# A change to a kernel

A Trainium2 kernel in raw Bass. Each change is traced through the code before it is run; then its result is given, and at the end why.

## The inputs

From the reference program:

~~~python
D_MODEL = 2048
BATCH = 1
SEQ = 256
DEPTH = 2
DEC_BATCH = 1
DEC_SEQ = 64
PAST_LEN = 256
CHUNK = 64
N_A = (DEPTH + 1) // 2
N_C = DEPTH // 2
EPS = 1e-6
RET_HEADS = 8
RET_DK = 128
RET_DV = 128
RET_WIDTH = RET_HEADS * RET_DV
POOL_WINDOWS = (2, 4, 8, 16)
POOL_GROUPS = 4
POOL_WIDTH = D_MODEL // 2
POOL_GROUP_DIM = POOL_WIDTH // POOL_GROUPS
POOL_BUF = max(POOL_WINDOWS) - 1
IN_A = 2 * RET_HEADS * RET_DK + 2 * RET_WIDTH + POOL_WIDTH
ML_HEADS = 8
ML_DK = 128
ML_DV = 256
ML_QK = ML_HEADS * ML_DK
ML_V = ML_HEADS * ML_DV
ML_CONV = 4
IN_C = 2 * ML_QK + 2 * ML_V + 2 * ML_HEADS
D_FF = 5632
FFN_CONV = 3
kernel_name = 'streaming_retention_pool_mlstm_convffn'
_drawn_inputs = setup_inputs
def setup_inputs(seed: int = 0) -> dict:
    key = jax.random.key(seed)
    ks = iter(jax.random.split(key, 40))
    nrm = lambda shape, scale: scale * jax.random.normal(next(ks), shape, jnp.float32)
    return {
        'x_prompt': nrm((BATCH, SEQ, D_MODEL), 1.0),
        'x_sample': nrm((DEC_BATCH, DEC_SEQ, D_MODEL), 1.0),
        'state_ret': nrm((N_A, DEC_BATCH, RET_HEADS, RET_DK, RET_DV), 0.3),
        'cache_pool': nrm((N_A, DEC_BATCH, POOL_BUF, POOL_WIDTH), 1.0),
        'state_mlstm_C': nrm((N_C, DEC_BATCH, ML_HEADS, ML_DK, ML_DV), 0.3),
        'state_mlstm_n': nrm((N_C, DEC_BATCH, ML_HEADS, ML_DK), 0.3),
        'state_mlstm_m': nrm((N_C, DEC_BATCH, ML_HEADS), 1.0),
        'cache_mlstm_conv': nrm((N_C, DEC_BATCH, ML_CONV - 1, 2 * ML_QK), 1.0),
        'cache_ffn_conv': nrm((DEPTH, DEC_BATCH, FFN_CONV - 1, D_FF), 1.0),
        'norm_mix': 1.0 + nrm((DEPTH, D_MODEL), 0.02),
        'norm_ffn': 1.0 + nrm((DEPTH, D_MODEL), 0.02),
        'norm_final': 1.0 + nrm((D_MODEL,), 0.02),
        'w_in_a': nrm((N_A, D_MODEL, IN_A), D_MODEL ** -0.5),
        'w_pool': nrm((N_A, POOL_GROUPS, POOL_GROUP_DIM, POOL_GROUP_DIM), POOL_GROUP_DIM ** -0.5),
        'pool_scale': 1.0 + nrm((N_A, POOL_WIDTH), 0.1),
        'w_out_a': nrm((N_A, RET_WIDTH + POOL_WIDTH, D_MODEL), (RET_WIDTH + POOL_WIDTH) ** -0.5),
        'w_in_c': nrm((N_C, D_MODEL, IN_C), D_MODEL ** -0.5),
        'conv_c_w': nrm((N_C, ML_CONV, 2 * ML_QK), 0.5),
        'conv_c_b': nrm((N_C, 2 * ML_QK), 0.01),
        'b_i': nrm((N_C, ML_HEADS), 0.1),
        'b_f': jnp.linspace(3.0, 6.0, ML_HEADS, dtype=jnp.float32)[None, :] + nrm((N_C, ML_HEADS), 0.1),
        'ml_norm': 1.0 + nrm((N_C, ML_V), 0.02),
        'w_out_c': nrm((N_C, ML_V, D_MODEL), ML_V ** -0.5),
        'w_up': nrm((DEPTH, D_MODEL, D_FF), D_MODEL ** -0.5),
        'w_gate': nrm((DEPTH, D_MODEL, D_FF), D_MODEL ** -0.5),
        'ffn_conv_w': nrm((DEPTH, FFN_CONV, D_FF), 0.6),
        'ffn_conv_b': nrm((DEPTH, D_FF), 0.01),
        'w_down': nrm((DEPTH, D_FF, D_MODEL), D_FF ** -0.5),
    }
def setup_inputs(seed=0):
    import zlib
    import numpy as np
    out = dict(_drawn_inputs(seed))
    spreads = {}
    factors = {'norm_final': 2.91, 'ml_norm': 7.11, 'ffn_conv_b': 7.157}
    for name, (base, spread) in spreads.items():
        noise = np.random.default_rng([zlib.crc32(name.encode()), seed]).standard_normal(out[name].shape)
        drawn = base * np.exp(spread * noise) if base else spread * noise
        out[name] = __import__('jax').numpy.asarray(drawn.astype(out[name].dtype))
    for name, factor in factors.items():
        out[name] = (out[name] * factor).astype(out[name].dtype)
    return out
~~~

## The kernel

This version passes the check below. Parts that the changes do not touch are left out, as marked.

~~~python
from contextlib import ExitStack, contextmanager
import numpy as np
import concourse.bass as bass
from concourse import mybir
F32 = mybir.dt.float32
F32R = mybir.dt.float32r
ALU = mybir.AluOpType
ACT = mybir.ActivationFunctionType
P = 128
D_MODEL, SEQ, DEC_SEQ, PAST_LEN = 2048, 256, 64, 256
T = SEQ + DEC_SEQ
HEADS, DK = 8, 128
RET_DV, ML_DV = 128, 256
POOL_WIDTH, POOL_GROUPS, POOL_BUF = 1024, 4, 15
# ... lines 15 to 20 left out
UK, UM = 4, 2
UW = UK * UM * P
WIDE_LO = 512 - T
AHEAD = RING - 1
U_HEADS = 0
# ... lines 26 to 28 left out
FFN_UNITS = FT // UM * 8 + KT // UM * FT // UK
U_ML = U_FFN0 + FFN_UNITS
U_GATES = U_ML + 4
GATE_UNITS = 2
# ... lines 33 to 48 left out
        self.at, self.width = {}, 0
    def add(self, name, width):
        self.at[name] = (self.width, width)
# ... lines 52 to 54 left out
COL = Layout()
for name, width in (("mix0", KT), ("mix1", KT), ("ffn0", KT), ("ffn1", KT), ("final", KT), ("pool_scale", 8),
                    ("conv_c_w", 16 * ML_CONV), ("conv_c_b", 16), ("ml_norm", 16),
                    ("ffn_w0", FT * FFN_CONV), ("ffn_w1", FT * FFN_CONV), ("ffn_b0", FT), ("ffn_b1", FT),
                    ("conv_hist", 16 * 3), ("pool_hist", 8 * POOL_BUF), ("ffn_hist0", FT * 2), ("ffn_hist1", FT * 2),
# ... lines 60 to 69 stand in the diff
    def inc(self, ins):
        ins.then_inc(self.sem, 1)
        self.n += 1
# ... lines 73 to 76 left out
def counted(engine, trips, per):
    for c, k in per:
        assert c.i is None
        c.base, c.n = c.base + c.n, 0
    with engine.Fori(0, trips) as i:
        for c, k in per:
            c.i, c.per = i, k
        yield i
    for c, k in per:
        assert c.n == k, (c.sem, c.n, k)
        c.base, c.n, c.i, c.per = c.base + k * trips, 0, None, 0
class Unit:
    def __init__(self, first, i=None, per=0):
        assert per % RING == 0
        self.first, self.i, self.per = first, i, per
# ... lines 92 to 94 left out
    def number(self, add=0):
        return self.first + add if self.i is None else self.i * self.per + (self.first + add)
    def turn(self, scale, add):
        known = self.first // RING * scale + add
        return known if self.i is None else self.i * (self.per // RING * scale) + known
# ... lines 100 to 102 left out
def trunk_kernel(nc, x_in, weights, w_pool_in, cols_in, consts_in, ret_tables_in, ret_state_in, ml_state_in,
                 y_out, ret_out, pool_out, c_out, m_out, conv_out, ffn_out, m_scratch):
    with ExitStack() as ctx:
        def sb(name, width, dt=F32, parts=P):
# ... lines 107 to 114 left out
        con = sb("con", CON.width)
# ... lines 116 to 119 left out
        WORK = 11240
        work = sb("work", WORK)
        used = [0]
        HALF = T // 2
        def piece(width, restart=False):
            if restart:
                used[0] = 0
            at = used[0]
            used[0] += width
            assert used[0] <= WORK, used
            return work[:, at:at + width]
        EXT = POOL_BUF + SEQ + POOL_BUF + DEC_SEQ
        SC = SEQ + P + DEC_SEQ
        w_pool = piece(2048, restart=True)
        sin_r = piece(T)
# ... lines 135 to 148 stand in the diff
        pooled = piece(2 * T)
        pool_rows = piece(8 * 2 * POOL_BUF)
        QE = 3 + SEQ + 3 + DEC_SEQ
        QW = QE - 3
        TP = 3 * P
# ... lines 154 to 169 left out
        blocks_kv, h_t = piece(2 * TP), vm_pad
# ... lines 171 to 180 left out
        left, left_t = piece(4 * P), piece(4 * P)
        left_blocks, left_t_blocks = (v.rearrange("p (m b t) -> p m b t", m=4, b=4) for v in (left, left_t))
        sq_last, z = piece(2 * T), piece(KT * T)
        sq_before = low_gate
        def y_piece(ap, g):
# ... lines 186 to 193 stand in the diff
        h_rows = h_t.rearrange("p (e n s a) -> p e n s a", e=2, n=3, s=4)
        def part(b):
            return slice(b * 32, (b + 1) * 32)
        def tiles_of(s):
            return slice(0, 3 - s // 2)
        def two(ap, width=T):
# ... lines 200 to 214 left out
        ident, ones = con[:, CON["ident"]:CON["ident"] + P], con[:, CON["ones"]:CON["ones"] + P]
        eps, eps4 = con[:, CON["eps"]:CON["eps"] + 1], con[:, CON["eps4"]:CON["eps4"] + 1]
        late = con[:, CON["late"]:CON["late"] + SEQ]
# ... lines 218 to 220 left out
        ab = ctx.enter_context(nc.psum_tensor("ab", [P, 4, 512], F32))
# ... lines 222 to 230 left out
        def sems(text):
            return [sem(name) for name in text.split()]
# ... lines 233 to 235 left out
        zeros_ready, first_a_hi, first_w_hi, first_a, first_w = sems(
            "zeros_ready first_a_hi first_w_hi first_a first_w")
        mix_loaded, cols_loaded, con_loaded, w_pool_loaded, ret_table_loaded, ret_s0_loaded, c_loaded = sems(
            "mix_loaded cols_loaded con_loaded w_pool_loaded ret_table_loaded ret_s0_loaded c_loaded")
        ret_stored, c_stored, y_stored, rows_stored = sems("ret_stored c_stored y_stored rows_stored")
        hi_ready, lo_ready, unit_used, pair_taken = sems("hi_ready lo_ready unit_used pair_taken")
        a_hi_ready, a_ready, sq_done, pool_step = sems("a_hi_ready a_ready sq_done pool_step")
        norm_sum, norm_std, rt_ready = sems("norm_sum norm_std rt_ready")
        first_squares, first_sum, last_added, last_squares, z_ready, rt_half = sems(
            "first_squares first_sum last_added last_squares z_ready rt_half")
# ... lines 246 to 252 stand in the diff
        conv_ready, up_ready, f_ready, gelu_ready, up_hi = sems("conv_ready up_ready f_ready gelu_ready up_hi")
        gates_dve, gates_act, gates_turned, gates_tok = sems(
            "gates_dve gates_act gates_turned gates_tok")
# ... lines 256 to 263 stand in the diff
            "h_ready h_turned o_tanh_ready ml_y ml_y_hi ml_b_ready")
        y_ready, y_ready_pool = sems("y_ready y_ready_pool")
        gate_scaled, left_summed, left_turned, left_placed, left_added, squares_before = sems(
# ... lines 267 to 276 left out
        def _(sp):
# ... lines 278 to 292 left out
            for k in range(UK):
                part = slice(k * UM * P, (k + 1) * UM * P)
# ... lines 295 to 303 left out
            sp.dma_start(con[:], consts_in).then_inc(con_loaded, 16)
            load(Unit(5))
            sp.dma_start(ret_table, ret_tables_in[0]).then_inc(ret_table_loaded, 16)
# ... lines 307 to 322 left out
            first = U_HEADS + HEADS * 8 + 8
# ... lines 324 to 372 left out
        def _(pool):
# ... lines 374 to 400 left out
        def _(pe):
# ... lines 402 to 421 left out
            def wide_quad(u, q, quads, act, taken, group, apart=False, fresh=None, out=left_bank):
# ... lines 423 to 465 left out
                late = fresh is not None and q == quads - 2
# ... lines 467 to 477 left out
            def first_norm():
                pe.wait_ge(con_loaded, 16)
                pe.wait_ge(first_sum, 1)
                small(ab[:, 0, 0:T], ones, first_sq[:, 0:T]).then_inc(norm_sum, 1)
            def norm(k):
                pe.wait_ge(sq_done, k)
                small(ab[:, 0, 0:T], ones, sq_sum[:]).then_inc(norm_sum, 1)
            def turn(out, src, width, parts=P):
# ... lines 486 to 503 stand in the diff
                small(ab[:, 3, P:SEQ], v_tok[:, P:2 * P], s_t[:, SEQ:SEQ + P], start=False)
                small(ab[:, 3, SEQ:T], v_tok[:, 2 * P:3 * P], s_t[:, SEQ + P:SC], stop=False)
                small(ab[:, 3, SEQ:T], ret_s0, q_dec, start=False)
                small(ab[:, 0, 0:P], k_tok[:, 0:P], v_tok[:, 0:P], stop=False)
                small(ab[:, 0, 0:P], k_tok[:, P:2 * P], v_tok[:, P:2 * P], start=False)
                small(ab[:, 0, P:2 * P], k_tok[:, 2 * P:3 * P], v_tok[:, 2 * P:3 * P])\
                    .then_inc(ret_summed, 1)
            def ret_square_sum(h):
                pe.wait_ge(ret_sq, h + 1)
                small(ab[:, 1, 0:T], ones, o_sq).then_inc(ret_sq_sum, 1)
            def pool_product(j):
                pe.wait_ge(pooled_ready, j + 1)
                pe.wait_ge(b_ready, HEADS + 2 * j)
                for m in range(2):
                    for c in range(2):
                        at = (2 * (POOL_GROUPS - 1 - j) + c) * 2 * P + m * P
                        last = small(ab[:, 2 + m, 0:T], w_pool[:, at:at + P], pooled[:, c * T:(c + 1) * T],
# ... lines 521 to 528 stand in the diff
                    ret_square_sum(h)
# ... lines 530 to 563 left out
            for j in range(8):
                q, kg = divmod(j, 4)
                unit(Unit(8 + j), kg, 4, a, q, q + 1)
                if j == 0:
# ... lines 568 to 574 stand in the diff
                    ret_square_sum(0)
# ... lines 576 to 709 left out
        def _(act):
            def split(u):
                if not u.exists:
                    return
                act.wait_ge(raw_loaded[u.slot], u.turn(16, 16))
# ... lines 715 to 717 left out
                nc.scalar.activation(w_hi[:, at:at + UW], raw[:, at:at + UW], ACT.Copy).then_inc(hi_ready, 1)
# ... lines 719 to 725 left out
            def norm(k):
                act.wait_ge(norm_sum, k + 1)
                nc.scalar.activation(std[:], ab[:, 0, 0:T], ACT.Sqrt, scale=1.0 / D_MODEL, bias=eps)\
                    .then_inc(norm_std, 1)
# ... lines 730 to 735 stand in the diff
                nc.scalar.activation(o_sq, ab[:, 3, 0:T], ACT.Square).then_inc(ret_sq, 1)
            def ret_std_of(h):
                act.wait_ge(ret_sq_sum, h + 1)
                nc.scalar.activation(o_std, ab[:, 1, 0:T], ACT.Sqrt, scale=4.0 / RET_DV, bias=eps4)\
                    .then_inc(ret_std, 1)
            def ret_mix(h):
                act.wait_ge(mix_ready, h + 1)
                act.wait_ge(cols_loaded, 16)
# ... lines 744 to 749 stand in the diff
                if j == 5:
                    ret_std_of(h)
                if j == 7:
                    ret_mix(h)
# ... lines 754 to 786 left out
            for j in range(8):
                split(Unit(8 + AHEAD + j))
# ... lines 789 to 806 stand in the diff
                if j in (8, 11, 15):
# ... lines 808 to 839 left out
            def ffn_upper(g, t):
                act.wait_ge(up_ready, g + 1)
                act.wait_ge(cols_loaded, 16)
                nc.scalar.activation(highs(b, t), two(up), ACT.Copy).then_inc(up_hi, 1)
# ... lines 844 to 848 left out
            def ffn(unit0, pair0, k_norm, g0, weight, next_weight, group):
                for n, (f, k, u0, p0, down_u, down_p) in enumerate(ffn_blocks(unit0, pair0)):
# ... lines 851 to 884 left out
                    else:
                        for m in range(1, 4):
                            for j in range(2 * quads):
                                split(Unit(down_u + AHEAD + 2 * quads * m + j))
                                if j in (1, 2):
# ... lines 890 to 892 left out
                                    else:
                                        act.wait_ge(pair_taken, down_p + done + 1)
# ... lines 895 to 900 left out
                else:
                    act.wait_ge(pair_taken, down_p + KT // UM - 1)
# ... lines 903 to 921 left out
            def qk_tanh_of(h):
# ... lines 923 to 940 stand in the diff
                for s in (0, 2):
                    for f in range(4):
                        last = nc.scalar.activation(h_rows[part(f), :, tiles_of(s), s, :],
                                                    h_blocks[part(s), :, tiles_of(s), f, :], ACT.Copy)
                last.then_inc(h_placed_act, 1)
# ... lines 946 to 953 left out
            def ml_std_of(h):
                act.wait_ge(ml_var, h + 1)
                nc.scalar.activation(m_std, m_std, ACT.Sqrt, scale=4.0).then_inc(ml_std, 1)
            def ml_h(h):
                act.wait_ge(ml_rs, h + 1)
                for n in range(3):
                    last = nc.scalar.activation(h_n[:, n * ML_DV:(n + 1) * ML_DV], ab[:, n, 0:ML_DV], ACT.Copy,
                                                scale=m_rs[:, n:n + 1])
                last.then_inc(h_ready, 1)
            def o_tanh_of(h):
                act.wait_ge(pair_taken, h * 3 + (PR_ML + 3))
                nc.scalar.activation(o_tanh, o_z, ACT.Tanh, scale=0.5).then_inc(o_tanh_ready, 1)
            def ml_upper(h):
                act.wait_ge(ml_y, h + 1)
# ... lines 968 to 972 left out
            def ml_tail(h, j):
# ... lines 974 to 980 left out
                if j == 5:
# ... lines 982 to 989 stand in the diff
                    ml_upper(HEADS - 1)
            def ml_steps(h, j):
                if j == 5:
                    qk_tanh_of(h)
                if j == 6:
                    ml_place_k(h)
                    ml_weights(h)
                if j == 9:
                    ml_place_v(h)
                if j == 11:
                    ml_squares(h)
# ... lines 1001 to 1015 left out
            for j in range(12):
# ... lines 1017 to 1021 left out
                if j == 3:
                    ml_std_of(0)
                if j == 4:
                    ml_h(0)
# ... lines 1026 to 1038 stand in the diff
            for m in range(2):
                act.wait_ge(last_added, m + 1)
# ... lines 1041 to 1045 left out
        def _(dve):
            step = Count(dve_step)
            V = nc.vector
            def own():
                dve.wait_ge(dve_step, step.value())
# ... lines 1051 to 1072 left out
            def used(u_last):
# ... lines 1074 to 1090 left out
            def add_wide_to_x(p, b, units, taken):
# ... lines 1092 to 1095 left out
                V.tensor_tensor(two(tiles(x, p * 2))[:, :, 0:WIDE_LO], lows_of(b),
                                two(tiles(x, p * 2))[:, :, 0:WIDE_LO], ALU.add).then_inc(pair_taken, 1)
                dve.wait_ge(pair_taken, taken)
            half = slice(0, P // 2), slice(P // 2, P)
            def ret_rotated(h, units, cos, sin):
# ... lines 1101 to 1105 left out
                last.then_inc(pair_taken, 1)
                dve.wait_ge(pair_taken, h * 2 + 1)
            def ret_qk(h, units):
                ret_rotated(h, units, cos_r, sin_r)
                V.tensor_tensor(q_t, q_t, q_swap, ALU.add)
                V.tensor_tensor(k_t, k_t, k_swap, ALU.add).then_inc(qk_ready, 1)
                dve.wait_ge(qk_ready, h + 1)
            def first_qk():
                ret_rotated(0, 7, con[:, CON["cos"]:CON["cos"] + T], con[:, CON["sin"]:CON["sin"] + T])
                V.tensor_tensor(q_t, q_t, q_swap, ALU.add)
                V.tensor_tensor(k_t, k_t, k_swap, ALU.add).then_inc(qk_raw, 1)
            def first_qk_scaled():
                dve.wait_ge(qk_raw, 1)
                V.tensor_tensor(q_t, q_t, rt[:], ALU.mult)
                V.tensor_tensor(k_t, k_t, rt[:], ALU.mult).then_inc(qk_ready, 1)
                dve.wait_ge(qk_ready, 1)
            def ret_weigh(h):
                dve.wait_ge(ret_table_loaded, h * 16 + 16)
                dve.wait_ge(ret_scores, h + 1)
                s = ab[:, 2, :]
# ... lines 1126 to 1146 stand in the diff
                        dve.wait_ge(ret_stored, h * 16)
                    V.tensor_copy(s_new[:, 0:RET_DV], ab[:, 0, 0:P])
                    V.scalar_tensor_tensor(s_new[:, RET_DV:2 * RET_DV], ret_s0,
# ... lines 1150 to 1156 stand in the diff
                    own()
                    V.tensor_tensor(mix, mix, o_rs, ALU.mult).then_inc(mix_ready, 1)
                if j == 7:
                    dve.wait_ge(mix_ready, h + 1)
                    dve.wait_ge(mix_hi, h + 1)
                    V.tensor_tensor(low(b, h), mix, high(b, h).bitcast(F32), ALU.subtract)\
                        .then_inc(b_ready, 1)
            def pool_steps(j, units, then=None):
# ... lines 1165 to 1177 left out
                V.tensor_tensor(ext[:, :, s0:EXT], src[:, :, SEQ:T], both(rt[:])[:, :, SEQ:T], ALU.mult)\
                    .then_inc(pair_taken, 1)
                dve.wait_ge(pair_taken, taken)
# ... lines 1181 to 1186 left out
                src, width = ext, EXT
# ... lines 1188 to 1249 left out
            for j in range(8):
                split(Unit(8 + AHEAD + j))
# ... lines 1252 to 1264 stand in the diff
                if j == 4:
                    ret_tail(0, 3, stored=False)
# ... lines 1267 to 1283 stand in the diff
                split(Unit(U_POOL + AHEAD + j))
                ret_tail(HEADS - 1, j)
# ... lines 1286 to 1338 left out
            def ffn_conv(layer, t, g):
# ... lines 1340 to 1342 left out
                for n in range(FFN_CONV):
                    for m in range(2):
# ... lines 1345 to 1348 left out
                        else:
                            if m == 0:
                                own()
                            ins = V.scalar_tensor_tensor(conv[:, m, :], ext[:, m, n:n + GW], w, conv[:, m, :],
# ... lines 1353 to 1482 left out
            ends = slice(SEQ - 1, T, DEC_SEQ)
            def gates(j):
# ... lines 1485 to 1531 left out
                if j == 3:
                    dve.wait_ge(gates_turned, 1)
                    V.tensor_copy(g_tok, ab[:, 0, 0:TP]).then_inc(gates_tok, 1)
            def ml_qk(h, units, b):
# ... lines 1536 to 1541 left out
                V.tensor_tensor(ext[:, :, s0:QE], banks(b)[:, :, SEQ:T], both(rt[:])[:, :, SEQ:T], ALU.mult)\
                    .then_inc(pair_taken, 1)
                dve.wait_ge(pair_taken, h * 3 + (PR_ML + 1))
                rows = conv_rows[:, bass.ds(h * 12, 12)].rearrange("p (m g t) -> p m g t", m=2, g=2)
                for n in range(ML_CONV):
                    for m in range(2):
# ... lines 1548 to 1551 left out
                        else:
                            if m == 0:
                                own()
                            ins = V.scalar_tensor_tensor(z[:, m, :], ext[:, m, n:n + QW], w, z[:, m, :],
# ... lines 1556 to 1562 left out
            def ml_silu(h):
                dve.wait_ge(qk_conv, h + 1)
                dve.wait_ge(qk_tanh_ready, h + 1)
                V.scalar_tensor_tensor(qk, two(qk_tanh, QW), 1.0, qk, ALU.add, ALU.mult).then_inc(qk_silu, 1)
            def ml_turn_k(h):
# ... lines 1568 to 1581 stand in the diff
                dve.wait_ge(m_loaded, h * 16 + 16)
                for n, (dst, src, t) in enumerate(((0, 0, SEQ), (SEQ, P, P), (TP, SEQ, P))):
                    last = V.scalar_tensor_tensor(late_x[:, dst:dst + t], m_b[:, src:src + t], gate_of(n, h),
                                                  late[:, 0:t], ALU.subtract, ALU.max)
# ... lines 1586 to 1593 stand in the diff
                dve.wait_ge(iw_ready, h + 1)
# ... lines 1595 to 1601 stand in the diff
                dve.wait_ge(pair_taken, h * 3 + (PR_ML + 2))
                V.transpose(blocks_kv, vm_pad).then_inc(vm_turned, 1)
            def ml_place_v(h):
                dve.wait_ge(vm_turned, h + 1)
# ... lines 1606 to 1612 stand in the diff
                V.transpose(num_sq, h_n).then_inc(h_turned, 1)
            def ml_place_h(h):
# ... lines 1615 to 1619 left out
                last.then_inc(h_placed, 1)
# ... lines 1621 to 1644 left out
            def ml_rs_of(h):
                dve.wait_ge(ml_std, h + 1)
                V.reciprocal(m_rs, m_std).then_inc(ml_rs, 1)
            def ml_o(h, units, b):
                used(units)
                V.tensor_tensor(two(o_z), banks(b), both(rt[:]), ALU.mult).then_inc(pair_taken, 1)
            def ml_gate(h):
                dve.wait_ge(o_tanh_ready, h + 1)
                dve.wait_ge(h_placed, h + 1)
                dve.wait_ge(h_placed_act, h + 1)
                V.scalar_tensor_tensor(two(o_z), two(o_tanh), 1.0, two(h_t, TP)[:, :, 0:T], ALU.add, ALU.mult)\
                    .then_inc(ml_y, 1)
            def ml_lower(h):
                dve.wait_ge(ml_y, h + 1)
# ... lines 1659 to 1675 left out
            def ml_steps(h, j, first, b):
                if j == 4:
                    ml_qk(h, first + 4, b)
                if j == 5:
                    ml_silu(h)
                    ml_turn_k(h)
                if j == 6:
                    ml_late(h)
                    ml_place_k(h)
# ... lines 1685 to 1691 stand in the diff
                if j == 11:
                    ml_states(h, True)
                    ml_var_of(h)
# ... lines 1695 to 1703 left out
            for j in range(12 + GATE_UNITS):
# ... lines 1705 to 1714 left out
                if j == 4:
                    ml_qk(0, U_ML + 4, 0)
                if j == 5:
                    ml_silu(0)
                    ml_turn_k(0)
# ... lines 1720 to 1729 stand in the diff
                if j == 12:
# ... lines 1731 to 1735 left out
            for j in range(12):
                split(Unit(U_ML + AHEAD + GATE_UNITS + 12 + j))
                if j == 0:
                    ml_o(0, U_ML + GATE_UNITS + 12, 0)
                if j == 2:
                    ml_states(0, False)
# ... lines 1742 to 1756 stand in the diff
                    for j in range(12):
# ... lines 1758 to 1771 stand in the diff
                if j == 2:
# ... lines 1773 to 1795 left out
def shape_constants():
# ... lines 1797 to 1800 left out
    lg = np.log1p(-(2.0 ** (-5.0 - np.arange(HEADS, dtype=np.float64))))
    con = np.zeros((P, CON.width), np.float32)
    def put(name, value, rows=P):
        at, width = CON.at[name]
        con[0:rows, at:at + width] = np.asarray(value).reshape(rows, width)
    put("cos", np.concatenate([np.cos(ang)] * 2))
    put("sin", np.concatenate([np.sin(ang), -np.sin(ang)]))
    s, t = np.arange(P)[:, None], np.arange(SEQ)[None, :]
# ... lines 1809 to 1819 stand in the diff
    put("eps", np.full(P, EPS))
    put("eps4", np.full(P, 4 * EPS))
# ... lines 1822 to 1828 stand in the diff
    return w.reshape(k // (UK * P), UK, P, m // (UM * P), UM * P).transpose(3, 0, 2, 1, 4).reshape(-1, P, UW)
def kernel(**inputs):
# ... lines 1831 to 1840 left out
    turned = w[HEADS * RET_DV:].reshape(POOL_GROUPS, -1, D_MODEL)[::-1].reshape(-1, D_MODEL)
# ... lines 1842 to 1857 left out
    for layer, at in ((0, U_FFN0), (1, U_FFN1)):
        f = 0
        for k in BLOCKS:
            rows = slice(f * P, (f + k) * P)
            gate, up = (units_of(a[n][layer][:, rows]).reshape(k // 2, 4, P, UW) for n in ("w_gate", "w_up"))
# ... lines 1863 to 1879 left out
    def put(name, v, rows=P):
        at, width = COL.at[name]
        cols[0:rows, at:at + width] = v.reshape(rows, width)
# ... lines 1883 to 1899 left out
    con, tables = shape_constants()
# ... lines 1901 to 1928 left out
    return tuple(np.ascontiguousarray(v) for v in out)
~~~

## The check

Each version is built for the chip and then run in the instruction-level simulator with its race detector on. The run must end, and the outputs must be finite and agree with the reference within bounds. A version can fail by a data race, a semaphore race, a deadlock, NaN or inf, wrong values, a read of memory that it has not written, or a refusal by the build. The simulator fills memory that was never written with NaN and refuses most reads of bytes that still belong to an earlier tile.

## Change 1, to the kernel above

~~~diff
--- before.py
+++ after.py
@@ -60,10 +60,10 @@
                     ("b_i", 1), ("b_f", 1), ("m0", 1)):
     COL.add(name, width)
 CON = Layout()
-for name, width in (("cos", T), ("sin", T), ("late", SEQ), ("ident", P), ("ones", P), ("kdec", 3 * HEADS),
+for name, width in (("cos", T), ("sin", T), ("late", SEQ), ("ident", P), ("ones", P),
                     ("gamma_l", HEADS), ("pool_fix", POOL_GROUPS * 16), ("eps", 1), ("eps4", 1)):
     CON.add(name, width)
-RET_TABLE = SEQ + DEC_SEQ
+RET_TABLE = SEQ + DEC_SEQ + T
 class Count:
     def __init__(self, sem):
         self.sem, self.base, self.n, self.i, self.per = sem, 0, 0, None, 0
@@ -135,14 +135,18 @@
         ret_table, ret_s0 = piece(RET_TABLE), piece(RET_DV)
         heads_only = used[0]
         first_sq = work[:, heads_only + 6 * T:heads_only + 6 * T + 16 * T]
-        q_t, k_pad, q_swap, k_swap, cos_r = (piece(w) for w in (T, 3 * P, T, T, T))
-        v_pad, z_g, tanh_g, gate = (piece(w) for w in (3 * P, T, T, T))
-        k_t, v_t = k_pad[:, 0:T], v_pad[:, 0:T]
+        q_t, k_pad = piece(T), piece(3 * P)
+        k_blocks_at = used[0]
+        q_swap, k_swap, cos_r = piece(T), piece(T), piece(T)
+        v_t, z_g, tanh_g, gate = (piece(T) for _ in range(4))
+        k_t = k_pad[:, 0:T]
         k_tok, v_tok = piece(3 * P), piece(3 * P)
         s_t = piece(SC)
         q_dec = piece(DEC_SEQ)
         s_new = piece(2 * RET_DV)
-        o_sq, o_std, o_rs, mix = (piece(T) for _ in range(4))
+        o_sq, o_std = piece(T), piece(T)
+        v_blocks_at = used[0]
+        o_rs, mix = piece(T), piece(T)
         pool_ext = piece(2 * EXT)
         assert 5 * T >= 4 * EXT
         pool_a, pool_b = (work[:, heads_only + n * EXT:heads_only + (n + 2) * EXT] for n in (0, 2))
@@ -186,8 +190,15 @@
             return ap[:, g * KT // 2 * HALF:(g + 1) * KT // 2 * HALF]
         def z_tile(t):
             return z.rearrange("p (h k t) -> p h k t", h=2, k=KT)[:, :, t, :]
-        k_blocks = blocks_kv[:, 0:TP].rearrange("p (n s a) -> p n s a", n=3, s=4)
-        v_blocks = blocks_kv.rearrange("p (e n s a) -> p e n s a", e=2, n=3, s=4)
+        def token_blocks(at):
+            return work[:, at:at + 3 * P].rearrange("p (n s a) -> p n s a", n=3, s=4)
+        k_blocks, v_blocks = token_blocks(k_blocks_at), token_blocks(v_blocks_at)
+        def turned_block(turned, s, f):
+            return turned[f * 32:(f + 1) * 32, 0:3 - s // 2, s, :]
+        def token_rows(tok, s, f):
+            return tok.rearrange("p (n c) -> p n c", n=3)[s * 32:(s + 1) * 32, 0:3 - s // 2, f * 32:(f + 1) * 32]
+        mk_blocks = blocks_kv[:, 0:TP].rearrange("p (n s a) -> p n s a", n=3, s=4)
+        mv_blocks = blocks_kv.rearrange("p (e n s a) -> p e n s a", e=2, n=3, s=4)
         h_blocks = num_sq.rearrange("p (n e f a) -> p e n f a", n=3, e=2, f=4)
         k_rows = kw_tok.rearrange("p (n c) -> p n c", n=3)
         v_rows = vm_tok.rearrange("p (n c) -> p n c", n=3)[:, :, 0:ML_DV].rearrange("p n (e c) -> p e n c", e=2)
@@ -246,7 +257,9 @@
         dve_step, = sems("dve_step")
         qk_raw, qk_ready, ret_intra, v_tok_ready, ret_state, mix_ready = sems(
             "qk_raw qk_ready ret_intra v_tok_ready ret_state mix_ready")
-        ret_scores, v_turned, ret_summed, ret_sq_sum = sems("ret_scores v_turned ret_summed ret_sq_sum")
+        ret_scores, ret_summed, ret_sq_sum = sems("ret_scores ret_summed ret_sq_sum")
+        v_turned, v_tok_act, k_turned, k_tok_ready, k_tok_act, gate_ready = sems(
+            "v_turned v_tok_act k_turned k_tok_ready k_tok_act gate_ready")
         gate_tanh, ret_sq, ret_std, mix_hi = sems("gate_tanh ret_sq ret_std mix_hi")
         b_ready, = sems("b_ready")
         pooled_ready, pool_summed, pool_hi = sems("pooled_ready pool_summed pool_hi")
@@ -256,8 +269,8 @@
         rows_in_dram, m_loaded = sems("rows_in_dram m_loaded")
         qk_conv, qk_tanh_ready, qk_silu, late_ready, iw_ready, dw_ready, ml_intra, vm_tok_ready = sems(
             "qk_conv qk_tanh_ready qk_silu late_ready iw_ready dw_ready ml_intra vm_tok_ready")
-        k_turned, k_tok_ready, k_tok_act, vm_tok_act, h_placed, h_placed_act = sems(
-            "k_turned k_tok_ready k_tok_act vm_tok_act h_placed h_placed_act")
+        mk_turned, mk_tok_ready, mk_tok_act, vm_tok_act, h_placed, h_placed_act = sems(
+            "mk_turned mk_tok_ready mk_tok_act vm_tok_act h_placed h_placed_act")
         ml_scores, vm_turned, ml_summed, num_sq_ready, ml_state, ml_var, ml_std, ml_rs = sems(
             "ml_scores vm_turned ml_summed num_sq_ready ml_state ml_var ml_std ml_rs")
         h_ready, h_turned, o_tanh_ready, ml_y, ml_y_hi, ml_b_ready = sems(
@@ -486,18 +499,14 @@
                 return nc.tensor.transpose(out, src, ident[0:parts, 0:parts])
             def ret_scores_of(h):
                 pe.wait_ge(qk_ready, h + 1)
-                for n in range(3):
-                    turn(ab[:, 0, n * P:(n + 1) * P], k_pad[:, n * P:(n + 1) * P], P)
                 small(ab[:, 2, 0:SEQ], k_t[:, 0:P], q_t[:, 0:SEQ])
                 small(ab[:, 2, SEQ:SEQ + P], k_t[:, P:SEQ], q_t[:, P:SEQ])
                 small(ab[:, 2, SEQ + P:SC], k_pad[:, SEQ:3 * P], q_t[:, SEQ:T]).then_inc(ret_scores, 1)
-            def ret_turn_v(h):
-                pe.wait_ge(pair_taken, h * 2 + 2)
-                for n in range(3):
-                    last = turn(ab[:, 1, n * P:(n + 1) * P], v_pad[:, n * P:(n + 1) * P], P)
-                last.then_inc(v_turned, 1)
             def ret_sums(h):
                 pe.wait_ge(v_tok_ready, h + 1)
+                pe.wait_ge(v_tok_act, h + 1)
+                pe.wait_ge(k_tok_ready, h + 1)
+                pe.wait_ge(k_tok_act, h + 1)
                 pe.wait_ge(ret_intra, h + 1)
                 pe.wait_ge(ret_s0_loaded, h * 16 + 16)
                 small(ab[:, 3, 0:SEQ], v_tok[:, 0:P], s_t[:, 0:SEQ], stop=False)
@@ -521,8 +530,6 @@
                                      start=c == 0, stop=c == 1)
                 last.then_inc(pool_summed, 1)
             def ret_tail(h, j):
-                if j == 1:
-                    ret_turn_v(h)
                 if j == 2:
                     ret_sums(h)
                 if j == 4:
@@ -568,7 +575,6 @@
                     first_norm()
                 if j == 2:
                     ret_scores_of(0)
-                    ret_turn_v(0)
                 if j == 4:
                     ret_sums(0)
                 if j == 5:
@@ -730,6 +736,18 @@
             def ret_gate(h):
                 act.wait_ge(pair_taken, h * 2 + 2)
                 nc.scalar.activation(tanh_g, z_g, ACT.Tanh, scale=0.5).then_inc(gate_tanh, 1)
+            def ret_place_v(h):
+                act.wait_ge(v_turned, h + 1)
+                for s in (0, 2):
+                    for f in range(4):
+                        last = nc.scalar.activation(token_rows(v_tok, s, f), turned_block(v_blocks, s, f), ACT.Copy)
+                last.then_inc(v_tok_act, 1)
+            def ret_place_k(h):
+                act.wait_ge(k_turned, h + 1)
+                for s in (0, 2):
+                    for f in range(4):
+                        last = nc.scalar.activation(token_rows(k_tok, s, f), turned_block(k_blocks, s, f), ACT.Copy)
+                last.then_inc(k_tok_act, 1)
             def ret_squares(h):
                 act.wait_ge(ret_summed, h + 1)
                 nc.scalar.activation(mix, ab[:, 3, 0:T], ACT.Copy)
@@ -744,6 +762,7 @@
                 nc.scalar.activation(high(b, h), mix, ACT.Copy).then_inc(mix_hi, 1)
             def ret_tail(h, j):
                 if j == 1:
+                    ret_place_v(h)
                     ret_gate(h)
                 if j == 4:
                     ret_squares(h)
@@ -789,18 +808,24 @@
                 if j == 0:
                     act.wait_ge(con_loaded, 16)
                     norm(0)
+                if j == 1:
+                    ret_place_k(0)
                 if j == 2:
+                    ret_place_v(0)
                     ret_gate(0)
                 if j == 5:
                     ret_squares(0)
                 if j == 6:
                     ret_std_of(0)
+                    ret_place_k(1)
                 if j == 7:
                     ret_mix(0)
             with act.Fori(0, HEADS - 2) as i:
                 for j in range(8):
                     split(Unit(16 + AHEAD + j, i, 8))
                     ret_tail(i + 1, j)
+                    if j == 6:
+                        ret_place_k(i + 2)
             for j in range(16):
                 split(Unit(U_POOL + AHEAD + j))
                 ret_tail(HEADS - 1, j)
@@ -923,18 +948,18 @@
                 act.wait_ge(qk_conv, h + 1)
                 nc.scalar.activation(two(qk_tanh, QW), qk, ACT.Tanh, scale=0.5).then_inc(qk_tanh_ready, 1)
             def ml_place_k(h):
-                act.wait_ge(k_turned, h + 1)
+                act.wait_ge(mk_turned, h + 1)
                 for s in (0, 2):
                     for f in range(4):
                         last = nc.scalar.activation(k_rows[part(s), tiles_of(s), part(f)],
-                                                    k_blocks[part(f), tiles_of(s), s, :], ACT.Copy)
-                last.then_inc(k_tok_act, 1)
+                                                    mk_blocks[part(f), tiles_of(s), s, :], ACT.Copy)
+                last.then_inc(mk_tok_act, 1)
             def ml_place_v(h):
                 act.wait_ge(vm_turned, h + 1)
                 for s in (0, 2):
                     for f in range(4):
                         last = nc.scalar.activation(v_rows[part(s), :, tiles_of(s), part(f)],
-                                                    v_blocks[part(f), :, tiles_of(s), s, :], ACT.Copy)
+                                                    mv_blocks[part(f), :, tiles_of(s), s, :], ACT.Copy)
                 last.then_inc(vm_tok_act, 1)
             def ml_place_h(h):
                 act.wait_ge(h_turned, h + 1)
@@ -982,8 +1007,6 @@
                     ml_upper(h)
             def ml_last(j):
                 if j == 0:
-                    ml_std_of(HEADS - 1)
-                    ml_h(HEADS - 1)
                     o_tanh_of(HEADS - 1)
                     ml_place_h(HEADS - 1)
                 if j == 1:
@@ -1026,13 +1049,16 @@
                 ml_steps(1, j)
                 if j == 6:
                     ml_place_h(0)
-                if j == 8:
+                if j == 10:
                     ml_upper(0)
             with act.Fori(0, HEADS - 2) as i:
                 for j in range(12):
                     split(Unit(U_ML + AHEAD + GATE_UNITS + 24 + j, i, 12))
                     ml_steps(i + 2, j)
                     ml_tail(i + 1, j)
+            nc.scalar.preload_act_table(ACT.Sqrt)
+            ml_std_of(HEADS - 1)
+            ml_h(HEADS - 1)
             out_groups(U_OUTC, PR_OUTC, "ffn1", ml_last, OUT_GROUPS + FFN_GROUPS)
             ffn(U_FFN1, PR_FFN1, 3, FT // 2, "ffn1", None, 2 * OUT_GROUPS + FFN_GROUPS)
             nc.scalar.preload_act_table(ACT.Sqrt)
@@ -1126,21 +1152,34 @@
                 V.tensor_tensor(s_t[:, 0:SEQ], s[:, 0:SEQ], ret_table[:, 0:SEQ], ALU.mult)
                 V.tensor_tensor(s_t[:, SEQ:SEQ + P], s[:, SEQ:SEQ + P], ret_table[:, 0:P], ALU.mult)
                 V.tensor_tensor(s_t[:, SEQ + P:SC], s[:, SEQ + P:SC], ret_table[:, 0:DEC_SEQ], ALU.mult)
-                for n in range(3):
-                    V.tensor_scalar(k_tok[:, n * P:(n + 1) * P], ab[:, 0, n * P:(n + 1) * P],
-                                    con[:, bass.ds(h + (CON["kdec"] + n * HEADS), 1)], None, ALU.mult)
-                V.tensor_tensor(q_dec, q_t[:, SEQ:T], ret_table[:, SEQ:RET_TABLE], ALU.mult).then_inc(ret_intra, 1)
+                V.tensor_tensor(q_dec, q_t[:, SEQ:T], ret_table[:, SEQ:T], ALU.mult).then_inc(ret_intra, 1)
+            def ret_turn_k(h):
+                dve.wait_ge(ret_table_loaded, h * 16 + 16)
+                step.inc(V.tensor_tensor(k_swap, k_t, ret_table[:, T:RET_TABLE], ALU.mult))
+                own()
+                V.transpose(q_swap, k_swap).then_inc(k_turned, 1)
+            def ret_place_k(h):
+                dve.wait_ge(k_turned, h + 1)
+                for s in (1, 3):
+                    for f in range(4):
+                        last = V.tensor_copy(token_rows(k_tok, s, f), turned_block(k_blocks, s, f))
+                last.then_inc(k_tok_ready, 1)
             def ret_tail(h, j, stored=True):
                 if j == 0:
                     used(h * 8 + 8)
                     V.tensor_tensor(v_t, bank(1, 0), rt[:], ALU.mult)
                     V.tensor_tensor(z_g, bank(1, 1), rt[:], ALU.mult).then_inc(pair_taken, 1)
+                    dve.wait_ge(pair_taken, h * 2 + 2)
+                    V.transpose(o_rs, v_t).then_inc(v_turned, 1)
+                if j == 1:
+                    dve.wait_ge(v_turned, h + 1)
+                    for s in (1, 3):
+                        for f in range(4):
+                            last = V.tensor_copy(token_rows(v_tok, s, f), turned_block(v_blocks, s, f))
+                    last.then_inc(v_tok_ready, 1)
                 if j == 2:
                     dve.wait_ge(gate_tanh, h + 1)
-                    dve.wait_ge(pair_taken, h * 2 + 2)
-                    V.scalar_tensor_tensor(gate, tanh_g, 1.0, z_g, ALU.add, ALU.mult)
-                    dve.wait_ge(v_turned, h + 1)
-                    V.tensor_copy(v_tok, ab[:, 1, 0:3 * P]).then_inc(v_tok_ready, 1)
+                    V.scalar_tensor_tensor(gate, tanh_g, 1.0, z_g, ALU.add, ALU.mult).then_inc(gate_ready, 1)
                 if j == 3:
                     dve.wait_ge(ret_summed, h + 1)
                     if stored:
@@ -1150,7 +1189,7 @@
                                            con[:, bass.ds(h + CON["gamma_l"], 1)], ab[:, 0, P:2 * P],
                                            ALU.mult, ALU.add).then_inc(ret_state, 1)
                 if j == 6:
-                    dve.wait_ge(v_tok_ready, h + 1)
+                    dve.wait_ge(gate_ready, h + 1)
                     dve.wait_ge(ret_std, h + 1)
                     step.inc(V.tensor_tensor(mix, mix, gate, ALU.mult))
                     step.inc(V.reciprocal(o_rs, o_std))
@@ -1252,13 +1291,17 @@
                 if j == 0:
                     norm(0)
                     V.memset(two(pool_ext, EXT)[:, :, 0:POOL_BUF], 0.0)
-                    V.memset(v_pad[:, T:3 * P], 0.0)
+                    V.memset(k_tok, 0.0)
+                    V.memset(v_tok, 0.0)
                     first_qk_scaled()
                     V.tensor_tensor(cos_r, con[:, CON["cos"]:CON["cos"] + T], rt[:], ALU.mult)
                     step.inc(V.tensor_tensor(sin_r, con[:, CON["sin"]:CON["sin"] + T], rt[:], ALU.mult))
+                    ret_turn_k(0)
                 if j == 1:
                     ret_tail(0, 0)
+                    ret_place_k(0)
                 if j == 2:
+                    ret_tail(0, 1)
                     ret_weigh(0)
                 if j == 3:
                     ret_tail(0, 2)
@@ -1267,17 +1310,22 @@
                 if j == 5:
                     own()
                     ret_qk(1, 12)
+                    ret_turn_k(1)
                 if j == 6:
+                    ret_place_k(1)
                     ret_tail(0, 6)
                 if j == 7:
                     ret_tail(0, 7)
                     ret_weigh(1)
-            with counted(dve, HEADS - 2, [(step, 2)]) as i:
+            with counted(dve, HEADS - 2, [(step, 3)]) as i:
                 for j in range(8):
                     split(Unit(16 + AHEAD + j, i, 8))
                     ret_tail(i + 1, j)
                     if j == 4:
                         ret_qk(i + 2, i * 8 + 20)
+                    if j == 5:
+                        ret_turn_k(i + 2)
+                        ret_place_k(i + 2)
                     if j == 7:
                         ret_weigh(i + 2)
             for j in range(16):
@@ -1568,14 +1616,14 @@
                 dve.wait_ge(qk_silu, h + 1)
                 k = qk_pad[:, QP:2 * QP]
                 V.transpose(blocks_kv[:, 0:SEQ], k[:, 0:SEQ])
-                V.transpose(blocks_kv[:, SEQ:T], k[:, SEQ + 3:QW]).then_inc(k_turned, 1)
+                V.transpose(blocks_kv[:, SEQ:T], k[:, SEQ + 3:QW]).then_inc(mk_turned, 1)
             def ml_place_k(h):
-                dve.wait_ge(k_turned, h + 1)
+                dve.wait_ge(mk_turned, h + 1)
                 for s in (1, 3):
                     for f in range(4):
                         last = V.tensor_copy(k_rows[part(s), tiles_of(s), part(f)],
-                                             k_blocks[part(f), tiles_of(s), s, :])
-                last.then_inc(k_tok_ready, 1)
+                                             mk_blocks[part(f), tiles_of(s), s, :])
+                last.then_inc(mk_tok_ready, 1)
             def gate_of(n, h, at=0):
                 return g_tok[:, bass.ds(h + (n * P + at), 1)]
             def ml_late(h):
@@ -1586,8 +1634,8 @@
                 last.then_inc(late_ready, 1)
             def ml_weigh(h):
                 dve.wait_ge(ml_scores, h + 1)
-                dve.wait_ge(k_tok_ready, h + 1)
-                dve.wait_ge(k_tok_act, h + 1)
+                dve.wait_ge(mk_tok_ready, h + 1)
+                dve.wait_ge(mk_tok_act, h + 1)
                 for n in range(3):
                     V.tensor_scalar(kw_tok[:, n * P:(n + 1) * P], kw_tok[:, n * P:(n + 1) * P],
                                     gate_of(n, h, 32), 0.5 * DK ** -0.5, ALU.mult, ALU.mult)
@@ -1595,7 +1643,9 @@
                 V.scalar_tensor_tensor(q_iw[:, 0:DEC_SEQ], qk[:, 0, SEQ + 3:QW], 0.5, iw_b, ALU.mult, ALU.mult)
                 dve.wait_ge(dw_ready, h + 1)
                 V.scalar_tensor_tensor(sm_t, ab[:, 2, :], C_S, dw, ALU.mult, ALU.mult).then_inc(ml_intra, 1)
-            def ml_v(h, units, b):
+            def ml_v(h, units, b, gated):
+                if gated:
+                    dve.wait_ge(ml_y, h)
                 used(units)
                 V.tensor_tensor(two(vm_pad, TP)[:, :, 0:T], banks(b), both(rt[:]), ALU.mult).then_inc(pair_taken, 1)
             def ml_turn_v(h):
@@ -1606,7 +1656,7 @@
                 for s in (1, 3):
                     for f in range(4):
                         last = V.tensor_copy(v_rows[part(s), :, tiles_of(s), part(f)],
-                                             v_blocks[part(f), :, tiles_of(s), s, :])
+                                             mv_blocks[part(f), :, tiles_of(s), s, :])
                 last.then_inc(vm_tok_ready, 1)
             def ml_turn_h(h):
                 dve.wait_ge(h_ready, h + 1)
@@ -1685,7 +1735,7 @@
                 if j == 7:
                     ml_weigh(h)
                 if j == 8:
-                    ml_v(h, first + 8, 1 - b)
+                    ml_v(h, first + 8, 1 - b, True)
                     ml_turn_v(h)
                 if j == 9:
                     ml_place_v(h)
@@ -1720,10 +1770,12 @@
                 if j < 9:
                     gates(j - 6)
                 if j == 8:
+                    ml_v(0, U_ML + GATE_UNITS + 8, 1, False)
+                if j == 9:
                     ml_place_k(0)
-                    ml_v(0, U_ML + GATE_UNITS + 8, 1)
                 if j == 10:
-                    dve.wait_ge(k_tok_act, 1)
+                    dve.wait_ge(mk_tok_ready, 1)
+                    dve.wait_ge(mk_tok_act, 1)
                     ml_turn_v(0)
                 if j == 11:
                     ml_place_v(0)
@@ -1742,15 +1794,15 @@
                     ml_var_of(0)
                 if j == 3:
                     ml_rs_of(0)
+                ml_steps(1, j, U_ML + GATE_UNITS + 12, 1)
                 if j == 5:
                     ml_turn_h(0)
                 if j == 6:
                     ml_place_h(0)
                 if j == 7:
                     ml_gate(0)
-                if j == 8:
+                if j == 10:
                     ml_lower(0)
-                ml_steps(1, j, U_ML + GATE_UNITS + 12, 1)
             with counted(dve, HEADS // 2 - 1, [(step, 16)]) as i:
                 for d in range(2):
                     first = i * 24 + (U_ML + GATE_UNITS + 24 + 12 * d)
@@ -1758,14 +1810,14 @@
                         split(Unit(U_ML + AHEAD + GATE_UNITS + 24 + 12 * d + j, i, 24))
                         if j == 0:
                             ml_o(i * 2 + (1 + d), first, 1 - d)
+                        ml_steps(i * 2 + (2 + d), j, first, d)
                         ml_tail(i * 2 + (1 + d), j)
-                        ml_steps(i * 2 + (2 + d), j, first, d)
             def extra_c(j):
                 if j == 0:
+                    ml_rs_of(HEADS - 1)
                     ml_o(HEADS - 1, U_OUTC, 1)
+                    ml_turn_h(HEADS - 1)
                     split(Unit(U_OUTC + AHEAD))
-                    ml_rs_of(HEADS - 1)
-                    ml_turn_h(HEADS - 1)
                     ml_place_h(HEADS - 1)
                 if j == 1:
                     ml_gate(HEADS - 1)
@@ -1809,11 +1861,6 @@
     put("late", np.where(t >= s, 0.0, 1e4))
     put("ident", np.eye(P))
     put("ones", np.ones((P, P)))
-    kdec = np.zeros((P, 3, HEADS))
-    for n in range(2):
-        kdec[:, n] = np.exp((SEQ - 1 - n * P - np.arange(P))[:, None] * lg) * DK ** -0.5
-    kdec[:DEC_SEQ, 2] = np.exp((DEC_SEQ - 1 - np.arange(DEC_SEQ))[:, None] * lg) * DK ** -0.5
-    put("kdec", kdec)
     put("gamma_l", np.tile(np.exp(DEC_SEQ * lg), (P, 1)))
     fix = np.stack([(2 << j) / np.minimum(np.arange(16) + 1, 2 << j) for j in range(POOL_GROUPS)])
     put("pool_fix", np.tile(fix.reshape(1, -1), (P, 1)))
@@ -1822,7 +1869,9 @@
     tables = np.zeros((HEADS, P, RET_TABLE), np.float32)
     for h in range(HEADS):
         tables[h, :, 0:SEQ] = np.where(t >= s, np.exp(lg[h] * np.maximum(t - s, 0)), 0.0) * DK ** -0.5
-        tables[h, :, SEQ:] = np.exp((np.arange(DEC_SEQ) + 1.0) * lg[h])[None, :]
+        tables[h, :, SEQ:T] = np.exp((np.arange(DEC_SEQ) + 1.0) * lg[h])[None, :]
+        ends = np.concatenate([SEQ - 1 - np.arange(SEQ), DEC_SEQ - 1 - np.arange(DEC_SEQ)])
+        tables[h, :, T:] = (np.exp(ends * lg[h]) * DK ** -0.5)[None, :]
     return con, tables
 def units_of(w):
     k, m = w.shape
~~~

### Trace

1. The hunks, in order.
- `CON`: drops `kdec`; `RET_TABLE` grows from 320 to 640 columns.
- Pieces: `v_pad` (384) becomes `v_t` (320). `k_blocks_at` is the start of `q_swap`, `v_blocks_at` the start of `o_rs`.
- Views: `token_blocks`, `turned_block`, `token_rows`; the mLSTM views become `mk_blocks` and `mv_blocks`.
- Semaphores: adds `v_tok_act`, `gate_ready`, `mk_turned`, `mk_tok_ready`, `mk_tok_act`; `k_turned`, `k_tok_ready` and `k_tok_act` now serve retention.
- PE: K and V turns leave `ab` banks 0 and 1; `ret_sums` gains three waits.
- ACT: `ret_place_v`, `ret_place_k`; `ml_upper(0)` moves to j 10; last head's std and h move before `out_groups`.
- DVE: `ret_turn_k`, `ret_place_k`, V turned in `ret_tail`, step count 3; `ml_v` gains a wait; steps go before tails; `extra_c` is reordered.
- Host: the decay of K moves into table columns T to 640.

2. Geometry. `V.transpose(q_swap, k_swap)` writes 320 columns, while the view is 384 wide. Does a read go past column 319? For s 0 and 1, `0:3 - s // 2` gives n 0..2, so the last column is 256+32+31 = 319. For s 2 and 3, n is 0..1, last column 255. Nothing beyond 319 is read. A DVE transpose works on 32x32 blocks, by the Trainium skill's VectorE page: the block at partitions 32f, columns 128n+32s becomes rows = tokens, columns = features. `token_rows` places it at partitions 32s, columns 128n+32f, which is token-major. All ten token blocks times four features are covered: ACT takes s 0,2 and DVE takes s 1,3.

3. Rows 64..127 of tile 2 are never placed. The state product `k_tok[:, 2 * P:3 * P]` by `v_tok[:, 2 * P:3 * P]` reads them. `V.memset(k_tok, 0.0)` and `V.memset(v_tok, 0.0)` at DVE j 0 fill them. ACT writes only after `k_turned` or `v_turned`, raised by later DVE instructions, so no memset lands on placed data. Both tiles lie inside `first_sq` (1920 to 7040 past `heads_only`; `k_tok` at 2944). The memsets follow `norm(0)`, which depends through ACT's `norm_std` on PE's read of `first_sq`. The bytes are free.

4. Values. The old factor for tile 0 was exp((255-p)lg), tile 1 exp((127-p)lg), tile 2 exp((63-p)lg), each times DK^-0.5. `ends` gives 255-t for t 0..255 and 63-t for the sample columns: the same numbers. The scaling goes into `k_swap`, so the scores still use unscaled `k_t`. `q_dec` reads columns 256..319, as before. Values agree.

5. `ret_turn_k(h)` on DVE. `k_t` is complete because `ret_qk` ends with `dve.wait_ge(qk_ready, h + 1)`, and head 0 with the wait in `first_qk_scaled`. The product into `k_swap` is counted in `step` and `own()` precedes the transpose. Head 0's `own()` also covers `sin_r`. The DVE placements wait on `k_turned`. Each same-engine read after write has its wait.

6. `q_swap` reuse. Can `ret_qk(h+1)` overwrite blocks ACT is still reading for head h? `ret_qk(i + 2)` is at j 4; `ret_tail(i + 1, 3)` waited `ret_summed` i+2, and PE's `ret_sums(i + 1)` waited `k_tok_act` i+2. For i=0: `ret_summed` 2, hence `k_tok_act` 2. For i=5: both 7. Head 0: `ret_tail(0, 3)` is at j 4, `ret_qk(1)` at j 5. Pool scratch (`pool_a`, 0..1400) also covers these blocks: head 7 is protected by `ret_tail(7, 3)`, provided the first pool pair is taken at j 4 or later. The pool loop is left out, but a pair needs four units of 16-tile depth, as `ret_qk` at j 4 shows. Closed as far as the printed lines go.

7. `k_tok` and `v_tok` reuse follows the same chain: every write for head h+1, on DVE or on ACT behind a turn semaphore, follows DVE's wait on `ret_summed` h+1, that is, PE's reads.

8. `o_rs` as V blocks. DVE writes `o_rs` at tail j 0 and again as the reciprocal at j 6. ACT reads between, in `ret_place_v`. The j 6 write follows `ret_std`, raised by ACT after that read in its queue, which is strict FIFO. `mix` is not touched, since columns stop at 319.

9. Removed `v_tok_ready` role in j 6: `gate_ready` h+1 now covers `gate`. The dropped `pair_taken` wait of j 2 is now in j 0, before the transpose. `z_g` is also complete there.

10. PSUM. Bank 0 is written by `ret_sums(h)`; DVE's earlier read of bank 0 (`s_new`, head h-1) precedes `ret_intra` h+1 in DVE order, and PE waits for that. In the retention heads bank 1 now holds only the square sum; ACT reads it before its next `ret_sq`. Bank 2 is unchanged. No two engines meet in a bank.

11. `step` in the counted loop: one from `ret_turn_k` at j 5, two from tail j 6, so 3 per trip over six trips. The assertion `c.n == k` holds.

12. Table timing. `ret_turn_k(1)` waits `ret_table_loaded` 32 at j 5, where the old first need was `ret_weigh(1)` at j 7. Could SP have queued that table behind a weight load that needs a later split? The per values 8, 12 and 24 make RING at most 4. With RING 4 and AHEAD 3, DVE at j 5 has split unit 16, so SP may reach the load of unit 20. The table may be issued any time after `ret_intra` 1 (DVE j 2, unit 13 split). A cycle needs the table to sit behind the load of unit 21 or 22. Those SP lines are left out. Overwriting is safe: `ret_turn_k(h)` reads before `ret_intra` h+1, if that is the wait SP uses. This point stays open, with a wide window on the good side.

13. Cross-engine progress. ACT j 6 waits `k_turned` 2, raised by DVE at j 5 once unit 11 is consumed; ACT has split unit 17 by then. PE at j 4 waits `v_tok_act` 1 (ACT j 2) and `k_tok_act` 1 (ACT j 1). DVE j 2 `ret_weigh(0)` waits `ret_scores` from PE j 2. No cycle. In the loop, `ret_sums(i + 1)` at j 2 needs K placed in the previous trip and V at ACT j 1, DVE j 0 and 1.

14. mLSTM. `ml_v(h)` overwrites `vm_pad`, which is `h_t`, read by `ml_gate(h - 1)`. The new wait `ml_y` >= h needs that gate issued earlier. Head 1: gate(0) is at j 7, `ml_v(1)` at j 8, wait value 1 is met. In the loop, ACT's tail has `ml_upper(h)` at `if j == 5:`, which waits `ml_y`; the DVE tail's gate line is left out, but would have to be around j 5 for that. Steps before tails on DVE matches ACT's order: at j 5 `ml_silu` waits `qk_tanh_ready`, issued by ACT steps before ACT's tail. No cycle.

15. Head 0: `ml_turn_v(0)` at j 10 overwrites `blocks_kv` after waits on `mk_tok_ready` and `mk_tok_act`. `ml_v(0)` at j 8 writes `vm_pad`, not those blocks.

16. Last head. ACT: std, then h, which waits `ml_rs` 8. DVE `extra_c(0)` begins with `ml_rs_of`, then `ml_o` needing only units before U_OUTC, already split; `ml_turn_h` waits `h_ready`, which ACT gives before its own next split. ACT's `o_tanh_of` and `ml_place_h` follow. It runs through.

17. Space and hardware. The visible retention pieces sum to 2048+320+640+128+7340 = 10476 columns, below 11240. Transposes and copies are SBUF to SBUF with starts at multiples of 32 and one tensor input. The five added semaphores are few.

18. Weighing. No fault follows from the printed lines. The riskiest new access is the DVE transpose into `q_swap` while ACT may still read the previous head's blocks; `dve.wait_ge(ret_summed, h + 1)` with PE's `k_tok_act` wait closes it. The remaining risk is a deadlock over the earlier table wait in unprinted SP lines. The forecast is a pass.

Verdict before the run: it passes the check (chance of passing: 80 in 100).

### Result

The version passed the check. It also gave the right result on a Trainium2 chip.

## Why change 1 passed

A near version failed with a data race:

~~~text
RaceCondition: Single-core race (core 0)
WRITE(work) without proper synchronization with prior op READ(work) which is DVE instruction #1674, but this WRITE is only synchronized with DVE instructions through #1667.
Prior Instruction I-22379 : DVE TensorScalarPtr wait:S[h_placed_act]>=1 out=[dt.float32@work_set+10566:[[11240, 128], [1, 640]]] in=[dt.float32@work_set+4856:[[11240, 128], [1, 640]], 1, dt.float32@work_set+7488:[[11240, 128], [384, 2], [1, 320]]] op0=AluOpType.add reverse0=False op1=AluOpType.mult reverse1=False apply_transpose=False is_tensor_scalar_addr=False is_scalar_tensor_tensor=True is_tensor_tensor_scan=False negate_second_output=False  update:S[ml_y]++1
[cut]
~~~

From that version to this one:

~~~diff
--- before.py
+++ after.py
@@ -1644,5 +1644,7 @@
                 dve.wait_ge(dw_ready, h + 1)
                 V.scalar_tensor_tensor(sm_t, ab[:, 2, :], C_S, dw, ALU.mult, ALU.mult).then_inc(ml_intra, 1)
-            def ml_v(h, units, b):
+            def ml_v(h, units, b, gated):
+                if gated:
+                    dve.wait_ge(ml_y, h)
                 used(units)
                 V.tensor_tensor(two(vm_pad, TP)[:, :, 0:T], banks(b), both(rt[:]), ALU.mult).then_inc(pair_taken, 1)
@@ -1734,5 +1736,5 @@
                     ml_weigh(h)
                 if j == 8:
-                    ml_v(h, first + 8, 1 - b)
+                    ml_v(h, first + 8, 1 - b, True)
                     ml_turn_v(h)
                 if j == 9:
@@ -1769,5 +1771,5 @@
                     gates(j - 6)
                 if j == 8:
-                    ml_v(0, U_ML + GATE_UNITS + 8, 1)
+                    ml_v(0, U_ML + GATE_UNITS + 8, 1, False)
                 if j == 9:
                     ml_place_k(0)
~~~

The easiest break was the mLSTM value buffer. `ml_v` writes `two(vm_pad, TP)`, and `h_t` is the same memory, which `ml_gate` of the previous head reads. Before the change, the peeled code ran `ml_lower(0)` at j 8 ahead of `ml_steps(1, j, ...)`, and `ml_lower` begins with `dve.wait_ge(ml_y, h + 1)`. That wait also protected the following `ml_v(1)`. The change puts `ml_steps` first and moves `ml_lower(0)` to j 10, so this cover is gone. Now `dve.wait_ge(ml_y, h)` inside `ml_v` replaces it.

The near version lacks only that wait. Its message names as prior read the DVE instruction #1674 that waits `h_placed_act` >= 1, reads two 320-column runs 384 apart and raises `ml_y`: this is `ml_gate(0)`. The message does not print the writing instruction; it is likely the `ml_v(1)` multiply at j 8, synchronized only through #1667.

The rule comes from the message: a DVE write over bytes that an earlier DVE instruction reads needs a wait reaching that read, or an explicit drain; queue order is not accepted. Head 0 passes `False`, as no gate came before it. Whether the near version harms a chip is not run; the Trainium skill's measured same-engine hazard is a read after write, not this write after read.

The trace in hindsight. The forecast was right. One detail of step 6 is false: `pool_a` covers only columns 0 to 700 past `heads_only`, and `q_swap`, which starts at 704, lies under `pool_b` (700 to 1400); the argument there holds for the scratch as a whole. Step 14 decided it: it named `vm_pad` as `h_t`, the read in `ml_gate(h - 1)` and the new wait on `ml_y`. It spoke of the gate being issued earlier, though the point of the wait is the gate's completion, and step 18 ranked the `q_swap` blocks as riskier. The pass settles the doubt of step 12 about the earlier table wait and the doubt of step 6 about the pool scratch, for this version. Steps 3 (DVE `norm`), 6 (pool loop), 12 (SP loads) and 14 (gate line in the DVE tail) rested partly on left-out lines.

To carry over. When steps of one head are reordered against the tail of the previous head, check each reused buffer for a wait that the old order supplied by accident, here `ml_y` through `ml_lower`. Under this race detector a DVE write after a DVE read also needs a wait that covers the read, or an explicit drain.
